# A change to a kernel

A Trainium2 kernel in Tile. Each change is traced through the code before it is run; then its result is given, and at the end why.

## The inputs

From the reference program:

~~~python
D_MODEL = 1024
BATCH = 1
SEQ = 512
DEPTH = 1
ATTN_GROUPS = ((128, 1), (512, 4), (2048, 16))
N_ATTN_GROUPS = len(ATTN_GROUPS)
HEADS_PER_GROUP = 6
ATTN_HEADS = N_ATTN_GROUPS * HEADS_PER_GROUP
HEAD_DIM = 64
ATTN_WIDTH = ATTN_HEADS * HEAD_DIM
ATTN_OUT_WIDTH = HEADS_PER_GROUP * HEAD_DIM
REL_BUCKETS = 32
REL_MAX_DISTANCE = 2048
POOL_WINDOWS = (2, 4, 8, 16)
POOL_WIDTH = D_MODEL
POOL_GROUP = POOL_WIDTH // len(POOL_WINDOWS)
SSD_INNER = D_MODEL
SSD_HEAD_DIM = 64
SSD_HEADS = SSD_INNER // SSD_HEAD_DIM
SSD_GROUPS = 2
SSD_STATE = 128
SSD_CONV = 4
SSD_CHUNK = 128
SSD_XBC = SSD_INNER + 2 * SSD_GROUPS * SSD_STATE
D_FF = 2816
FFN_CONV = 3
N_BRANCH = 3
NORM_EPS = 1e-6
IN_SPLIT_SIZES = (ATTN_WIDTH, ATTN_WIDTH, ATTN_WIDTH, POOL_WIDTH, SSD_INNER, SSD_XBC, SSD_HEADS, N_BRANCH * D_MODEL)
IN_WIDTH = sum(IN_SPLIT_SIZES)
kernel_name = "hybrid_gated_dilattn_pool_ssd_trunk"
~~~

The reference program's inputs, by name, type and shape:

~~~text
x: float32 [1, 512, 1024]
rel_bias: float32 [32, 18]
ln1_g: float32 [1, 1024]
w_in: float32 [1, 1024, 10128]
b_gate: float32 [1, 3072]
w_a: float32 [1, 384, 1024]
pool_w: float32 [1, 4, 256, 256]
pool_scale: float32 [1, 1024]
w_b: float32 [1, 1024, 1024]
ssd_conv_w: float32 [1, 4, 1536]
ssd_conv_b: float32 [1, 1536]
ssd_dt_bias: float32 [1, 16]
ssd_a_log: float32 [1, 16]
ssd_d: float32 [1, 16]
ssd_norm_w: float32 [1, 1024]
w_c: float32 [1, 1024, 1024]
w_o: float32 [1, 1024, 1024]
ln2_g: float32 [1, 1024]
ffn_w_up: float32 [1, 1024, 5632]
ffn_conv_w: float32 [1, 3, 5632]
ffn_conv_b: float32 [1, 5632]
ffn_w_down: float32 [1, 2816, 1024]
final_g: float32 [1024]
~~~

## The kernel

This version passes the check below.

~~~python
import math
from contextlib import ExitStack
import numpy as np
import concourse.bass as bass
import concourse.tile as tile
from concourse import mybir
from concourse._compat import with_exitstack
F32 = mybir.dt.float32
F32R = mybir.dt.float32r
AF = mybir.ActivationFunctionType
OP = mybir.AluOpType
AX = mybir.AxisListType
P = 128
S = 512
D = 1024
KD = D // P
EPS = 1e-6
HEADS = 6
DH = 64
AW = 1152
GROUPS = ((128, 1), (512, 4), (2048, 16))
BUCKETS = 32
MAXDIST = 2048
NEG = -1e30
SH = 16
DFF = 2816
KF = DFF // P
C_Q, C_K, C_V = 0, AW, 2 * AW
C_POOL = 3 * AW
C_Z = C_POOL + D
C_XBC = C_Z + D
C_DT = C_XBC + 1536
C_GATE = C_DT + SH
R_OFF = (0, 384, 640)
R_LEN = (384, 256, 256)
R_ALL = 896
STEPS = (1, 1, 4)
def _bucket(dist):
    half = BUCKETS // 2
    if dist < half:
        return dist
    large = half + int(math.log(dist / half) / math.log(MAXDIST / half) * (BUCKETS - half))
    return min(large, BUCKETS - 1)
def _constants():
    eye = np.eye(P, dtype=np.float32)
    tri = np.triu(np.ones((P, P), np.float32))
    hot = np.zeros((BUCKETS + 1, R_ALL), np.float32)
    for (window, dil), off, n, zero, step in zip(GROUPS, R_OFF, R_LEN, (255, 127, 127), STEPS):
        for j in range(n):
            rel = (zero - j) // step
            if (zero - j) % step == 0 and 0 <= rel <= window // dil:
                hot[_bucket(rel * dil), off + j] = 1.0
            else:
                hot[BUCKETS, off + j] = NEG
    ramp = np.ones((4, 16), np.float32)
    for g in range(4):
        w = 2 << g
        for t in range(w):
            ramp[g, t] = w / (t + 1.0)
    return {"c_eye": eye, "c_tri": tri, "c_hot": hot, "c_ramp": ramp}
class Job:
    def __init__(self, parts, k, c, body):
        self.parts, self.k, self.c, self.body = parts, k, c, body
        self.raw = self.split = None
        self.late = self.short = False
@with_exitstack
def trunk(ctx: ExitStack, tc, out, x, rel_bias, ln1_g, w_in, b_gate, w_a, pool_w, pool_scale, w_b,
          ssd_conv_w, ssd_conv_b, ssd_dt_bias, ssd_a_log, ssd_d, ssd_norm_w, w_c, w_o, ln2_g,
          ffn_w_up, ffn_conv_w, ffn_conv_b, ffn_w_down, final_g, c_eye, c_tri, c_hot, c_ramp):
    nc = tc.nc
    act, dve, pool, pe, sp = nc.scalar, nc.vector, nc.gpsimd, nc.tensor, nc.sync
    x, w_in, w_a, w_b, w_c, w_o = x[0], w_in[0], w_a[0], w_b[0], w_c[0], w_o[0]
    w_up, w_down = ffn_w_up[0], ffn_w_down[0]
    out = out[0]
    cpool = ctx.enter_context(tc.tile_pool(name="const", bufs=1))
    rows = ctx.enter_context(tc.tile_pool(name="rows", bufs=1))
    wraw = ctx.enter_context(tc.tile_pool(name="wraw", bufs=2))
    wspl = ctx.enter_context(tc.tile_pool(name="wspl", bufs=2))
    upool = ctx.enter_context(tc.tile_pool(name="upool", bufs=1))
    big = ctx.enter_context(tc.tile_pool(name="big", bufs=NBIG))
    alp = ctx.enter_context(tc.tile_pool(name="alp", bufs=6))
    ypool = ctx.enter_context(tc.tile_pool(name="ypool", bufs=2))
    tiny = ctx.enter_context(tc.tile_pool(name="tiny", bufs=8))
    psum = ctx.enter_context(tc.tile_pool(name="psum", bufs=4, space=bass.MemoryType.PSUM))
    dram = ctx.enter_context(tc.tile_pool(name="dram", bufs=1, space=bass.MemoryType.DRAM))
    if ORDERED:
        ctx.enter_context(tc.manual_schedule(engines=ORDERED))
    def T(name, dt=F32, shape=(P, S)):
        return big.tile(list(shape), dt, name=name, tag="t")
    def A(name):
        return alp.tile([P, S], F32, name=name, tag="al")
    def MM(name):
        return psum.tile([P, S], F32, name=name, tag="mm")
    def SM(name):
        return psum.tile([P, S], F32, name=name, tag="sm")
    def small(name, shape, dt=F32):
        return tiny.tile(list(shape), dt, name=name, tag="tiny")
    eye = cpool.tile([P, P], F32, name="eye")
    tri = cpool.tile([P, P], F32, name="tri")
    ones = cpool.tile([P, P], F32, name="ones")
    waiting, running = [], []
    second = []
    def flush():
        while second:
            second.pop(0)()
    def step():
        flush()
        for it in list(running):
            try:
                next(it)
            except StopIteration:
                running.remove(it)
        if waiting:
            it = waiting.pop(0)
            running.append(it)
            try:
                next(it)
            except StopIteration:
                running.remove(it)
    def after(n, it):
        for _ in range(n):
            yield
        yield from it
    def finish():
        while waiting or running:
            step()
    def fetch(job, cuts=1):
        raw = job.raw = wraw.tile([P, job.k, job.c], F32, name="raw", tag="raw")
        at = 0
        for src in job.parts:
            n = src.shape[-1] // cuts
            for i in range(cuts):
                sp.dma_start(raw[:, :, at:at + n], src[:, :, i * n:(i + 1) * n])
                at += n
    def split(job, cuts=1, later=False, eng=None, halves=False):
        k, c = job.k, job.c
        h = wspl.tile([P, k, c], F32R, name="wh", tag="wh")
        l = wspl.tile([P, k, c], F32R, name="wl", tag="wl")
        w = c // cuts
        job.split = h, l
        def high(i):
            o = slice(i * w, (i + 1) * w)
            act.copy(h[:, :, o], job.raw[:, :, o])
        def low(i):
            o = slice(i * w, (i + 1) * w)
            (eng or dve).tensor_tensor(l[:, :, o], job.raw[:, :, o], h[:, :, o].bitcast(F32),
                                       OP.subtract)
        def lows():
            for i in range(cuts):
                low(i)
                yield
        if halves:
            high(0)
            low(0)
            second.append(lambda: (high(1), low(1)))
            return
        for i in range(cuts):
            high(i)
        if later:
            return lows()
        for _ in lows():
            pass
    def wsrc(w, k0, k1, c0, c1):
        return w[k0 * P:k1 * P, c0:c1].rearrange("(k p) c -> p k c", p=P)
    def mm3(ps, wh, wl, xh, xl, ks, first=True, last=True, flip=False):
        n, total = 0, 3 * len(ks)
        for a, b in ((wh, xh), (wh, xl), (wl, xh)):
            for k in ks:
                l, r = (b(k), a(k)) if flip else (a(k), b(k))
                pe.matmul(ps, l, r, start=first and n == 0, stop=last and n == total - 1)
                n += 1
    def chunk_a(ps, ws, j, xh, xl, ks, lo=0, hi=S, k0=0):
        wh, wl = ws
        mm3(ps[:, lo:hi], lambda k: wh[:, k0 + k, j * P:(j + 1) * P],
            lambda k: wl[:, k0 + k, j * P:(j + 1) * P],
            lambda k: xh(k)[:, lo:hi], lambda k: xl(k)[:, lo:hi], ks)
    def jobs_a(w, c0, count, xh, xl, nk, evac, width=256):
        per = width // P
        for i in range(0, count, per):
            def body(ws, i=i):
                for j in range(per):
                    ps = MM("pa")
                    chunk_a(ps, ws, j, xh, xl, range(nk))
                    evac(i + j, ps)
                    if nk > 4 or j % 2:
                        step()
            yield Job([wsrc(w, 0, nk, c0 + i * P, c0 + i * P + width)], nk, width, body)
    def jobs_b(parts_of, c, xh, xl, nk, evac, kstep=4, mk=None, blocks=range(4), tail=0,
               turn_over=False):
        acc = {}
        starts = list(range(0, nk, kstep))
        held = []
        def use(k0, k1, ws, tb):
            wh, wl = ws
            mm3(acc[tb][:, :c], lambda k: wh[:, k - k0, :], lambda k: wl[:, k - k0, :],
                lambda k: xh(k, tb), lambda k: xl(k, tb), range(k0, k1),
                k0 == 0, k1 == nk, flip=True)
        for n, k0 in enumerate(starts):
            k1 = min(nk, k0 + kstep)
            def body(ws, n=n, k0=k0, k1=k1):
                if n == 0:
                    for tb in blocks:
                        acc[tb] = (mk or MM)("pb")
                late = n >= len(starts) - tail
                if late:
                    held.append((k0, k1, ws))
                if late and n < len(starts) - 1:
                    return
                for tb in blocks:
                    for a in (held if late else [(k0, k1, ws)]):
                        use(*a, tb)
                    if k1 == nk:
                        evac(tb, acc[tb])
                    if tb % 2:
                        step()
            job = Job(parts_of(k0, k1), k1 - k0, c, body)
            job.short = len(blocks) < 4
            if turn_over and n == len(starts) - 1:
                job.late = True
                def body(ws, job=job, inner=body):
                    late_split.append(job.prepare(later=True))
                    inner(ws)
                job.body = body
            yield job
    def rstd_of(ss, cols, n):
        sq, v, r, t, r2 = (small(nme, [P, cols]) for nme in ("sq", "v", "r", "rt", "r2"))
        dve.tensor_scalar(v, ss, 1.0 / n, EPS, OP.mult, OP.add)
        act.activation(sq, v, AF.Sqrt)
        dve.reciprocal(r, sq)
        if cols == 1:
            dve.scalar_tensor_tensor(t, r, v, r, OP.mult, OP.mult)
        else:
            dve.tensor_mul(t, r, r)
            dve.tensor_mul(t, t, v)
        dve.tensor_scalar(t, t, -0.5, 1.5, OP.mult, OP.add)
        dve.tensor_mul(r2, t, r)
        return r2
    def squares(eng, src, ss):
        junk = T("junk")
        if eng is act:
            act.activation(junk, src, AF.Square, accum_out=ss)
        else:
            dve.scalar_tensor_tensor(junk, src, 1.0, src, OP.mult, OP.mult, accum_out=ss)
    def grow(src):
        g = rows.tile([P, D], F32, name="grow", tag="grow")
        sp.dma_start(g, src.partition_broadcast(P))
        return g
    def norm_turn(us, uh, ul, tb):
        for h in range(2):
            ps = SM("uT")
            for j in range(4):
                pe.transpose(ps[:, j * P:(j + 1) * P], us[h][:, j * P:(j + 1) * P], eye)
            pv = ps.rearrange("p (j t) -> p j t", j=4)
            hh = uh[:, 4 * h:4 * h + 4, tb * P:(tb + 1) * P]
            act.copy(hh, pv)
            dve.tensor_sub(ul[:, 4 * h:4 * h + 4, tb * P:(tb + 1) * P], pv, hh.bitcast(F32))
    def norm_early(t, g):
        ss, v0, xg = small("ss", [P, 1]), cpool.tile([P, 1], F32, name=f"v0_{len(V0)}"), T("xg")
        squares(act, t, ss)
        dve.tensor_scalar(v0, ss, 1.0 / D, EPS, OP.mult, OP.add)
        pool.tensor_tensor(xg, t, g[:, :S], OP.mult)
        V0.append(v0)
        return v0, xg
    def norm_late(t, g, v0, outs):
        ss, v, sq, r, rt = (small(n, [P, 1]) for n in ("ss", "v", "sq", "r", "rt"))
        squares(act, t, ss)
        xg = T("xg")
        dve.tensor_tensor(xg, t, g[:, S:], OP.mult)
        dve.scalar_tensor_tensor(v, ss, 1.0 / D, v0, OP.mult, OP.add)
        act.activation(sq, v, AF.Sqrt)
        yield xg
        dve.reciprocal(r, sq)
        dve.scalar_tensor_tensor(rt, r, v, r, OP.mult, OP.mult)
        dve.tensor_scalar(rt, rt, -0.5, 1.5, OP.mult, OP.add)
        for o, src in outs(xg):
            dve.tensor_scalar(o, src, r, rt, OP.mult, OP.mult)
    V0 = []
    uh = upool.tile([P, KD, S], F32R, name="uh", tag="uh")
    ul = upool.tile([P, KD, S], F32R, name="ul", tag="ul")
    def uhk(k):
        return uh[:, k, :]
    def ulk(k):
        return ul[:, k, :]
    def columns(specs, name):
        total = sum(n for _, n in specs)
        r = T(name + "r")
        c = cpool.tile([P, total], F32, name=name)
        at, offs = 0, []
        for src, n in specs:
            sp.dma_start(r[at:at + n, :P], src)
            offs.append(at)
            at += n
        def turn():
            ps = SM(name + "p")
            pe.transpose(ps[:, :total], r[:total, :P], eye[:total, :total])
            dve.tensor_copy(c, ps[:, :total])
        return c, offs, turn
    bias = []
    def bias_rows():
        relb, hot = T("relb"), [T(f"hot{i}") for i in range(2)]
        dve.memset(relb[:, :18], 1.0)
        sp.dma_start(relb[:BUCKETS, :18], rel_bias)
        sp.dma_start(hot[0][:BUCKETS + 1, :S], c_hot[:, :S])
        sp.dma_start(hot[1][:BUCKETS + 1, :R_ALL - S], c_hot[:, S:])
        def part(tiles, lo, n):
            i = lo // S
            return tiles[i][:, lo - i * S:lo - i * S + n]
        def rows():
            rv = [T(f"rv{i}") for i in range(2)]
            rd = dram.tile([HEADS, R_ALL], F32, name="rdram")
            ps_r = [SM("psr0"), SM("psr1")]
            for g, (off, n) in enumerate(zip(R_OFF, R_LEN)):
                lo = off
                while lo < off + n:
                    m = min(off + n, (lo // S + 1) * S) - lo
                    pe.matmul(part(ps_r, lo, m)[:HEADS], relb[:BUCKETS + 1, 6 * g:6 * g + 6],
                              part(hot, lo, m)[:BUCKETS + 1], start=True, stop=True)
                    lo += m
            for i in range(2):
                m = (S, R_ALL - S)[i]
                dve.tensor_copy(rv[i][:HEADS, :m], ps_r[i][:HEADS, :m])
                sp.dma_start(rd[:, i * S:i * S + m], rv[i][:HEADS, :m])
            for i in range(6):
                b = T(f"b{i}")
                spans = ((0, 256, 0),) if i < 3 else ((1, P, 0), (2, P, 256))
                for g, width, at in spans:
                    src = bass.AP(tensor=rd.tensor, offset=rd.offset + R_OFF[g] + 2 * (i % 3) * R_ALL,
                                  ap=[[1, P], [R_ALL, 2], [1, width]])
                    sp.dma_start(b[:, at:at + 2 * width].rearrange("p (h c) -> p h c", h=2), src)
                bias.append(b)
            return
            yield
        return rows
    def bias_of(g, h):
        if g == 0:
            return bias[h // 2][:, (h % 2) * 256:(h % 2) * 256 + 256]
        o = 256 * (g - 1) + (h % 2) * P
        return bias[3 + h // 2][:, o:o + P]
    def perm(ap, g):
        return ap if g == 0 else ap.rearrange("p (j r) -> p r j", r=4)
    def grouped(ap, g):
        return ap.rearrange("p (r j) -> p r j", r=4)[:, :, ::-1]
    def blocked(ap, g):
        return ap.rearrange("p (r j) -> p r j", r=4) if g == 0 else perm(ap, g)
    def plain(ap, g):
        return ap if g == 0 else ap.rearrange("p (r j) -> p r j", r=4)
    dtr = cpool.tile([P, 4, SH], F32, name="dtr")
    V, QK, OT, NM, LS = {}, {}, {}, {}, {}
    def v_jobs(g):
        extra = SH if g == 0 else 0
        def parts(k0, k1):
            c = C_V + 384 * g
            r = [wsrc(w_in, k0, k1, c, c + 384)]
            if extra:
                r.append(wsrc(w_in, k0, k1, C_DT, C_DT + SH))
            return r
        def evac(tb, ps):
            t = T(f"v{g}")
            (act.copy if tb % 2 else dve.tensor_copy)(t[:, :384], ps[:, :384])
            if extra:
                dve.tensor_copy(dtr[:, tb, :], ps[:, 384:400])
            if g == 0:
                V[g, tb] = t
                return
            if tb == 0:
                for n in range(4):
                    V[g, n] = T(f"vr{g}")
            for n in range(4):
                sp.dma_start(V[g, n][32 * tb:32 * tb + 32, :384], t[n:P:4, :384])
        return jobs_b(parts, 384 + extra, lambda k, tb: uh[:, k, tb * P:(tb + 1) * P],
                      lambda k, tb: ul[:, k, tb * P:(tb + 1) * P], KD, evac)
    def qk_jobs(g):
        for i in range(3):
            def body(ws, i=i):
                for j, which in enumerate("qk"):
                    ps = MM("pqk")
                    chunk_a(ps, ws, j, uhk, ulk, range(KD))
                    t = T(f"{which}{g}")
                    if which == "q":
                        act.mul(grouped(t, g), blocked(ps, g), 0.125)
                    else:
                        dve.tensor_copy(plain(t, g), perm(ps, g))
                    QK[which, g, i] = t
                    step()
            cq, ck = C_Q + 384 * g + i * P, C_K + 384 * g + i * P
            yield Job([wsrc(w_in, 0, KD, cq, cq + P), wsrc(w_in, 0, KD, ck, ck + P)], KD, 256, body)
    def attend(g):
        nm = cpool.tile([P, 4, HEADS], F32, name=f"nm{g}")
        ls = cpool.tile([P, 4, HEADS], F32, name=f"ls{g}")
        if g == 0:
            banks = [[(1, 0, 2), (2, 1, 2)], [(3, 2, 2), (0, 0, 1)]]
        else:
            banks = [[(n, n, 1) for n in range(4)]]
        outs, probs, scores = {}, {}, {}
        def item(h, nb, bank):
            c, hh = h // 2, h % 2
            b = bias_of(g, h)
            off, spans = 0, []
            for n, kb, w in bank:
                spans.append((n, kb, w, off))
                off += w * P
            if hh == 0:
                q, k = QK["q", g, c], QK["k", g, c]
                pss = [SM("ps"), SM("ps")]
                for n, kb, w, o in spans:
                    for i in range(2):
                        r = slice(DH * i, DH * i + DH)
                        pe.matmul(pss[i][:, o:o + w * P], q[r, n * P:(n + 1) * P],
                                  k[r, kb * P:(kb + w) * P], start=True, stop=True)
                scores[c, nb] = pss
            ps = scores[c, nb][hh]
            total = off
            sb = T("sb")
            if g == 0 and total == 384:
                dve.tensor_tensor(sb[:, :256], ps[:, :256], b, OP.add)
                dve.tensor_tensor(sb[:, 256:384], ps[:, 256:384], b[:, P:], OP.add)
                for n, kb, w, off in spans:
                    dve.tensor_reduce(nm[:, n, h:h + 1], sb[:, off:off + w * P],
                                      AX.X, OP.max, negate=True)
            else:
                n = len(bank)
                dve.tensor_tensor(sb.rearrange("p (n c) -> p n c", n=n),
                                  ps.rearrange("p (n c) -> p n c", n=n),
                                  b.unsqueeze(1).to_broadcast([P, n, S // n]), OP.add)
                n0 = bank[0][0]
                dve.tensor_reduce(nm[:, n0:n0 + n, h], sb.rearrange("p (n c) -> p n c", n=n),
                                  AX.X, OP.max, negate=True)
            for n, kb, w, off in spans:
                act.activation(sb[:, off:off + w * P], sb[:, off:off + w * P], AF.Exp,
                               bias=nm[:, n, h:h + 1], accum_out=ls[:, n, h:h + 1])
            yield
            yield
            pt = SM("pt")
            for o in range(0, total, P):
                pe.transpose(pt[:, o:o + P], sb[:, o:o + P], eye)
            (act.copy if h % 2 else dve.tensor_copy)(sb[:, :total], pt[:, :total])
            probs[h, nb] = sb
            if h % 2 == 0:
                return
            yield
            if c not in outs:
                outs[c] = SM("po")
            po = outs[c]
            for n, kb, w, off in spans:
                for i in range(w):
                    for hh in range(2):
                        pe.matmul(po[DH * hh:DH * hh + DH, n * P:(n + 1) * P],
                                  V[g, kb + i][:, (2 * c + hh) * DH:(2 * c + hh + 1) * DH],
                                  probs[2 * c + hh, nb][:, off + i * P:off + (i + 1) * P],
                                  start=i == 0, stop=i == w - 1)
            if nb == len(banks) - 1:
                o = T(f"o{g}")
                act.copy(blocked(o, g), grouped(po, g))
                OT[g, c] = o
        def stats():
            for src, store, nme in ((nm, NM, "nmT"), (ls, LS, "lsT")):
                ps = SM("pst")
                for n in range(4):
                    pe.transpose(ps[:HEADS, n * P:(n + 1) * P], src[:, n, :], eye)
                t = T(nme)
                dve.tensor_copy(blocked(t[:HEADS], g), grouped(ps[:HEADS], g))
                store[g] = t
            return
            yield
        for c in range(3):
            for nb, bank in enumerate(banks):
                for hh in range(2):
                    waiting.append(item(2 * c + hh, nb, bank))
        waiting.append(after(2, stats()))
    AO = []
    def combine():
        mm, den, tmp = T("mmin"), T("den"), T("dtmp")
        yield
        dve.tensor_tensor(mm[:HEADS], NM[0][:HEADS], NM[1][:HEADS], OP.min)
        dve.tensor_tensor(mm[:HEADS], mm[:HEADS], NM[2][:HEADS], OP.min)
        for g in range(3):
            n = NM[g][:HEADS]
            dve.tensor_tensor(n, mm[:HEADS], n, OP.subtract)
            act.activation(n, n, AF.Exp)
        yield
        for g in range(3):
            n, l = NM[g][:HEADS], LS[g][:HEADS]
            dve.tensor_tensor(tmp[:HEADS] if g else den[:HEADS], n, l, OP.mult)
            if g:
                dve.tensor_tensor(den[:HEADS], den[:HEADS], tmp[:HEADS], OP.add)
        yield
        dve.reciprocal(tmp[:HEADS], den[:HEADS])
        wd = dram.tile([3, HEADS, S], F32, name="wd")
        for g in range(3):
            n = NM[g][:HEADS]
            pool.tensor_tensor(n, n, tmp[:HEADS], OP.mult)
            sp.dma_start(wd[g], n)
        yield
        for c in range(3):
            for g in range(3):
                wb = T("wb")
                for hh in range(2):
                    sp.dma_start(wb[DH * hh:DH * hh + DH, :],
                                 wd[g, 2 * c + hh, :].partition_broadcast(DH))
                pool.tensor_tensor(OT[g, c], OT[g, c], wb, OP.mult)
                if (3 * c + g) % 2:
                    yield
    def split_o(c):
        for g in (1, 2):
            dve.tensor_tensor(OT[0, c], OT[0, c], OT[g, c], OP.add)
        ah, al = T("ah", F32R), T("al", F32R)
        act.copy(ah, OT[0, c])
        AO.append((ah, al))
        yield
        dve.tensor_sub(al, OT[0, c], ah.bitcast(F32))
    ramp = cpool.tile([P, 4, 16], F32, name="ramp")
    DP, YB = {}, {}
    def pool_evac(m, ps):
        g = m // 2
        w = 2 << g
        u = T("pu")
        act.copy(u, ps)
        cur, sh = u, 1
        while sh < w:
            nxt = T("psw")
            pool.tensor_tensor(nxt[:, sh:], cur[:, sh:], cur[:, :S - sh], OP.add)
            pool.tensor_copy(nxt[:, :sh], cur[:, :sh])
            cur, sh = nxt, sh * 2
        pool.tensor_tensor(cur[:, :w], cur[:, :w], ramp[:, g, :w], OP.mult)
        def later():
            yield
            d = T("pd")
            dve.scalar_tensor_tensor(d, cur, 1.0 / w, u, OP.mult, OP.subtract)
            dh, dl = T("pdh", F32R), T("pdl", F32R)
            act.copy(dh, d)
            dve.tensor_sub(dl, d, dh.bitcast(F32))
            DP[m] = (dh, dl)
        running.append(later())
    def pool_out_job():
        def body(ws):
            for m in range(8):
                g, j = m // 2, m % 2
                ps = MM("ppw")
                chunk_a(ps, ws, j, lambda k: DP[2 * g + k][0], lambda k: DP[2 * g + k][1], range(2),
                        k0=2 * g)
                yh, yl = T("ybh", F32R), T("ybl", F32R)
                sc = col[:, o_ps + m:o_ps + m + 1]
                act.mul(yh, ps, sc)
                dve.scalar_tensor_tensor(yl, ps, sc, yh.bitcast(F32), OP.mult, OP.subtract)
                YB[m] = (yh, yl)
                if m % 4 == 3:
                    step()
        yield Job([pool_w[0].rearrange("g (k p) d -> p (g k) d", p=P)], 8, 256, body)
    XS, YT, Y = {}, {}, {}
    def xbc_evac(m, ps):
        if m < 8:
            if m % 4 == 0:
                Y[m // 4] = ypool.tile([P, 4, S], F32, name="xs", tag="xs")
            t = Y[m // 4][:, m % 4, :]
        else:
            t = T("xcv")
        act.activation(t, ps, AF.Identity, bias=col[:, o_cb + m:o_cb + m + 1],
                       scale=col[:, o_cw + 36 + m:o_cw + 36 + m + 1])
        for k in range(3):
            sh = 3 - k
            dve.scalar_tensor_tensor(t[:, sh:], ps[:, :S - sh],
                                     col[:, o_cw + 12 * k + m:o_cw + 12 * k + m + 1],
                                     t[:, sh:], OP.mult, OP.add)
        XS[m] = t
    n16 = 4 * SH
    cst = {}
    def ssd_prep():
        f = lambda nme: cst.setdefault(nme, cpool.tile([P, n16], F32, name=nme))
        b16 = cpool.tile([P, 2, SH], F32, name="b16")
        for i, src in enumerate((ssd_dt_bias, ssd_a_log)):
            sp.dma_start(b16[:, i, :], src[0].partition_broadcast(P))
        dr, gr = T("dr"), T("gr")
        sp.dma_start(dr[:8, S - 2:], ssd_d[0].rearrange("(c h) -> c h", h=2))
        sp.dma_start(gr[:8, :P], ssd_norm_w[0].rearrange("(c p) -> c p", p=P))
        yield
        dve.tensor_copy(dr[:8, :P].rearrange("p (h d) -> p h d", h=2),
                        dr[:8, S - 2:].unsqueeze(2).to_broadcast([8, 2, DH]))
        dgc = cst["dgc"] = cpool.tile([P, 16], F32, name="dgc")
        v4 = lambda t: t.rearrange("p (a b) -> p a b", a=4)
        bc = lambda i: b16[:, i, :].unsqueeze(1).to_broadcast([P, 4, SH])
        xx, t, u, s, zz, dtv, a = (f(nme) for nme in ("dtx", "dtt", "dtu", "dts", "dtz", "dtv", "dta"))
        dve.tensor_tensor(v4(xx), dtr, bc(0), OP.add)
        dve.scalar_tensor_tensor(t, xx, -1.0, xx, OP.mult, OP.max)
        act.activation(t, t, AF.Exp, scale=-1.0)
        act.activation(b16[:, 1, :], b16[:, 1, :], AF.Exp)
        yield
        dve.tensor_scalar(u, t, 2.0, None, OP.add)
        dve.reciprocal(u, u)
        dve.tensor_mul(s, t, u)
        dve.tensor_mul(zz, s, s)
        dve.tensor_scalar(u, zz, 2.0 / 17, 2.0 / 15, OP.mult, OP.add)
        for d in (13, 11, 9, 7, 5, 3, 1):
            dve.tensor_mul(u, u, zz)
            dve.tensor_scalar(u, u, 2.0 / d, None, OP.add)
        dve.tensor_mul(u, u, s)
        dve.scalar_tensor_tensor(dtv, xx, 0.0, u, OP.max, OP.add)
        dve.scalar_tensor_tensor(v4(a), v4(dtv), -1.0, bc(1), OP.mult, OP.mult)
        yield
        yield
        ps = SM("pcs")
        pe.matmul(ps[:, :n16], tri, a, start=True, stop=True)
        pe.matmul(ps[:, n16:2 * n16], ones, a, start=True, stop=True)
        for i, r in enumerate((dr, gr)):
            pe.transpose(ps[:, 2 * n16 + 8 * i:2 * n16 + 8 * i + 8], r[:8, :P], eye[:8, :8])
        dve.tensor_copy(dgc, ps[:, 2 * n16:2 * n16 + 16])
        acs, tot, dec = (f(nme) for nme in ("acs", "tot", "dec"))
        dve.tensor_copy(acs, ps[:, :n16])
        dve.tensor_copy(tot, ps[:, n16:2 * n16])
        dve.tensor_tensor(dec, tot, acs, OP.subtract)
        act.activation(dec, dec, AF.Exp)
        act.activation(tot, tot, AF.Exp)
        yield
        pt = SM("pact")
        for c in range(4):
            pe.transpose(pt[:SH, c * P:(c + 1) * P], acs[:, c * SH:(c + 1) * SH], eye)
        at, et = T("acst"), T("east")
        dve.tensor_copy(at[:SH], pt[:SH])
        ad = cst["ad"] = dram.tile([SH, S], F32, name="ad")
        sp.dma_start(ad, at[:SH])
        act.activation(et[:SH], pt[:SH], AF.Exp)
        ed = cst["ed"] = dram.tile([SH, S], F32, name="ed")
        sp.dma_start(ed, et[:SH])
    def hb(t, c, h0, n=8):
        return t[:, c * SH + h0:c * SH + h0 + n].unsqueeze(2).to_broadcast([P, n, DH])
    def h3(t):
        return t.rearrange("p (h d) -> p h d", h=8)
    btok, prev, done = {}, {}, set()
    def btok_item(gi):
        ps = SM("pbt")
        for c in range(4):
            pe.transpose(ps[:, c * P:(c + 1) * P], XS[8 + gi][:, c * P:(c + 1) * P], eye)
        t = btok[gi] = T("btok")
        act.copy(t, ps)
        return
        yield
    def ssd_item(c, gi):
        cs = slice(c * P, (c + 1) * P)
        dtv, acs, dec, tot, ad, ed = (cst[n] for n in ("dtv", "acs", "dec", "tot", "ad", "ed"))
        als = []
        for q in range(2):
            al = A("al")
            h0 = 8 * gi + 4 * q
            sp.dma_start(al.rearrange("p (h l) -> p h l", h=4), ad[h0:h0 + 4, cs].partition_broadcast(P))
            als.append(al)
        if c:
            ea = T("ea")
            for i in range(2):
                h0 = 8 * gi + i
                sp.dma_start(ea[DH * i:DH * i + DH].rearrange("p (j l) -> p j l", j=4),
                             ed[h0:h0 + 8 - i:2, cs].partition_broadcast(DH))
        ps = SM("pxs")
        for j in range(4):
            pe.transpose(ps[:, j * P:(j + 1) * P], XS[4 * gi + j][:, cs], eye)
        xc = T("xc")
        dve.tensor_tensor(h3(xc), h3(ps), hb(dtv, c, 8 * gi), OP.mult)
        y = Y[gi][:, :, cs]
        pcb = SM("pcb")
        pe.matmul(pcb[:, :P], XS[8 + gi][:, cs], XS[10 + gi][:, cs], start=True, stop=True)
        cbt = T("cbt", F32, (P, P))
        dve.tensor_tensor(cbt, pcb[:, :P], tri, OP.mult)
        if c < 3:
            xd = T("xd")
            pool.tensor_tensor(h3(xd), h3(xc), hb(dec, c, 8 * gi), OP.mult)
        yield
        for q in range(2):
            a3 = als[q].rearrange("p (h l) -> p h l", h=4)
            for j in range(4):
                i = c * SH + 8 * gi + 4 * q + j
                dve.tensor_scalar(a3[:, j, :], a3[:, j, :], acs[:, i:i + 1], 0.0, OP.subtract, OP.min)
            act.activation(als[q], als[q], AF.Exp)
        yield
        for q in range(2):
            a3 = als[q].rearrange("p (h l) -> p h l", h=4)
            dve.tensor_tensor(a3, a3, cbt.unsqueeze(1).to_broadcast([P, 4, P]), OP.mult)
        yield
        if c and c < 3:
            nw = T("st")
            pool.tensor_tensor(h3(nw), h3(prev[gi]), hb(tot, c, 8 * gi), OP.mult)
        yield
        py = SM("py")
        for j in range(4):
            for i in range(2):
                o, lo = (2 * j + i) * DH, (2 * j + i) % 4 * P
                pe.matmul(py[DH * i:DH * i + DH, j * P:(j + 1) * P], xc[:, o:o + DH],
                          als[j // 2][:, lo:lo + P], start=True, stop=True)
        by_j = lambda t: t.rearrange("p (j l) -> p j l", j=4)
        if c:
            po = SM("pyo")
            for j in range(4):
                pe.matmul(po[:, j * P:(j + 1) * P], prev[gi][:, j * P:(j + 1) * P], XS[10 + gi][:, cs],
                          start=True, stop=True)
            dve.tensor_tensor(ea, po, ea, OP.mult)
            dve.tensor_tensor(ea, ea, py, OP.add)
        for j in range(4):
            m = 4 * gi + j
            dve.scalar_tensor_tensor(y[:, j, :], y[:, j, :], cst["dgc"][:, m:m + 1],
                                     by_j(ea if c else py)[:, j, :], OP.mult, OP.add)
        done.add((c, gi))
        if c < 3:
            pst = SM("pst")
            pe.matmul(pst, btok[gi][:, cs], xd, start=True, stop=True)
            if c == 0:
                nw = T("st")
                act.copy(nw, pst)
            else:
                dve.tensor_tensor(nw, nw, pst, OP.add)
            prev[gi] = nw
    def ssd_start():
        for m in (8, 9, 0, 1, 2, 3, 10, 4, 5, 6, 7, 11):
            act.activation(XS[m], XS[m], AF.Silu)
        for gi in range(2):
            waiting.append(btok_item(gi))
        for c, gi, gap in SSD_ORDER:
            waiting.append(ssd_item(c, gi))
            for _ in range(gap):
                waiting.append(iter(()))
        for c in range(3):
            waiting.append(split_o(c))
    SQ = {0: [], 1: []}
    def z_jobs(gi):
        def evac(j, ps):
            t = T("zs")
            act.activation(t, ps, AF.Silu)
            running.append(gated(gi, j, t))
        return jobs_a(w_in, C_Z + S * gi, 4, uhk, ulk, KD, evac)
    def gated(gi, j, z):
        yield
        while (3, gi) not in done:
            yield
        y = Y[gi][:, j, :]
        dve.tensor_tensor(y, y, z, OP.mult)
        sq = T("sq")
        act.activation(sq, y, AF.Square)
        yield
        SQ[gi].append(sq)
        if len(SQ[gi]) > 1:
            (dve if len(SQ[gi]) == 4 else pool).tensor_tensor(SQ[gi][0], SQ[gi][0], sq, OP.add)
    def y_norm(gi):
        while len(SQ[gi]) < 4:
            yield
        yield
        ps = SM("pss")
        for tb in range(4):
            pe.matmul(ps[:, tb:tb + 1], SQ[gi][0][:, tb * P:(tb + 1) * P], ones[:, :1],
                      start=True, stop=True)
        r = rstd_of(ps[:, :4], 4, S)
        dg = T("dg")
        dve.tensor_tensor(dg.rearrange("p (b t) -> p b t", b=4), eye.unsqueeze(1).to_broadcast([P, 4, P]),
                          r.unsqueeze(2).to_broadcast([P, 4, P]), OP.mult)
        yield
        ps = SM("prb")
        pe.matmul(ps, ones, dg, start=True, stop=True)
        for j in range(4):
            y, m = Y[gi][:, j, :], 4 * gi + j
            dve.scalar_tensor_tensor(y, y, cst["dgc"][:, 8 + m:9 + m], ps, OP.mult, OP.mult)
            yh, yl = T("yth", F32R), T("ytl", F32R)
            act.copy(yh, y)
            YT[m] = (yh, yl)
            if j % 2:
                yield
                for q in (m - 1, m):
                    dve.tensor_sub(YT[q][1], Y[gi][:, q % 4, :], YT[q][0].bitcast(F32))
    MG, MH, SG = {}, {}, {}
    def gate_jobs(b, lo=0, hi=8):
        def evac(m, ps):
            s = SG[b, lo + m] = T("sg")
            o = o_bg + 8 * b + lo + m
            act.activation(s, ps, AF.Sigmoid, bias=col[:, o:o + 1])
        return jobs_a(w_in, C_GATE + b * D + lo * P, hi - lo, uhk, ulk, KD, evac)
    def branch_jobs(b, w, parts, nk, last=False):
        def evac(m, ps):
            s = SG[b, m]
            dve.tensor_tensor(s, s, ps, OP.mult)
            if m not in MG:
                MG[m] = s
                return
            (dve if last else pool).tensor_tensor(MG[m], MG[m], s, OP.add)
            if last:
                h, l = T("mgh", F32R), T("mgl", F32R)
                act.copy(h, MG[m])
                dve.tensor_sub(l, MG[m], h.bitcast(F32))
                MH[m] = (h, l)
        return jobs_a(w, 0, 8, lambda k: parts[k][0], lambda k: parts[k][1], nk, evac,
                      width=256 if nk > 4 else 512)
    X1 = {}
    nxt = {}
    late, late_split = [], []
    def load_x1():
        nxt["g2"] = grow(ln2_g[0])
        for tb in range(4):
            for h in range(2):
                t = X1[tb, h] = T("x1")
                sp.dma_start(t, x[tb * P:(tb + 1) * P, h * S:(h + 1) * S])
    def wo_jobs(pair, h):
        def evac(tb, ps):
            t = X1[tb, h]
            dve.tensor_tensor(t, t, ps, OP.add)
            if h == 0:
                nxt[tb] = norm_early(t, nxt["g2"])
                return
            if "uh" not in nxt:
                nxt["uh"] = upool.tile([P, KD, S], F32R, name="uh2", tag="uh")
                nxt["ul"] = upool.tile([P, KD, S], F32R, name="ul2", tag="ul")
            v0, xg0 = nxt[tb]
            us = [T("u0"), T("u1")]
            it = norm_late(t, nxt["g2"], v0, lambda xg1: ((us[0], xg0), (us[1], xg1)))
            next(it)
            def rest():
                next(it, None)
                yield
                norm_turn(us, nxt["uh"], nxt["ul"], tb)
            if pair == 0:
                r = rest()
                next(r)
                running.append(after(1, r))
            elif tb == 2:
                r2 = rest()
                next(r2)
                late.append(r2)
            else:
                late.append(rest())
                late_split.pop(0)()
        return jobs_b(lambda k0, k1: [wsrc(w_o, k0, k1, h * S, h * S + S)], S,
                      lambda k, tb: MH[k][0][:, tb * P:(tb + 1) * P],
                      lambda k, tb: MH[k][1][:, tb * P:(tb + 1) * P], KD, evac,
                      blocks=(2 * pair, 2 * pair + 1), turn_over=pair == 1 and h == 1)
    ACTS = {}
    wide = []
    ff = {}
    def ff_cols():
        ff["c0"], (ff["w0"],), t0 = columns([
            (ffn_conv_w[0].rearrange("k (c p) -> (k c) p", p=P)[0:128], 128)], "fcol0")
        ff["c1"], (ff["w1"], ff["b"]), t1 = columns([
            (ffn_conv_w[0].rearrange("k (c p) -> (k c) p", p=P)[128:132], 4),
            (ffn_conv_b[0].rearrange("(c p) -> c p", p=P), 44)], "fcol1")
        def turn():
            yield
            yield
            t0()
            t1()
        running.append(turn())
    def fw(k, m):
        i = 44 * k + m
        return ff["c0"][:, i:i + 1] if i < 128 else ff["c1"][:, i - 128:i - 127]
    HC = {}
    def up_evac(m, ps):
        t = HC[m] = T("hc")
        act.activation(t, ps, AF.Identity, bias=ff["c1"][:, ff["b"] + m:ff["b"] + m + 1], scale=fw(2, m))
        for k in range(2):
            sh = 2 - k
            dve.scalar_tensor_tensor(t[:, sh:], ps[:, :S - sh], fw(k, m), t[:, sh:], OP.mult, OP.add)
        if m < KF:
            act.activation(t, t, AF.Silu)
            return
        a = HC[m - KF]
        pool.tensor_tensor(a, a, t, OP.mult)
        def later():
            yield
            k = m - KF
            if k == 0:
                wide.extend(ypool.tile([P, 4, S], F32R, name=n, tag="xs") for n in ("fh", "fl"))
            h, l = (t[:, k, :] for t in wide) if k < 4 else (T("fh", F32R), T("fl", F32R))
            act.copy(h, a)
            dve.tensor_sub(l, a, h.bitcast(F32))
            ACTS[k] = (h, l)
        running.append(later())
    def up_jobs():
        held = []
        def opening(job, half):
            def body(ws):
                uh2, ul2 = nxt["uh"], nxt["ul"]
                low = job.prepare(later=True) if half == 0 else None
                if half == 0:
                    next(late[1])
                pss = [MM("pu") for _ in range(2)]
                def product(a, b, i):
                    for j in range(2):
                        for k in range(KD):
                            pe.matmul(pss[j][:, :256], a[:, k, j * P:(j + 1) * P], b[:, k, :256],
                                      start=i + k == 0, stop=i == 2 and k == KD - 1)
                product(ws[0], uh2, 0)
                product(ws[0], ul2, 1)
                next(late.pop(0), None)
                if low:
                    low()
                product(ws[1], uh2, 2)
                for j in range(2):
                    held.append((ws, j, pss[j], KF * half + j))
                if half == 0:
                    return
                for n, (ws_, j, ps, m) in enumerate(held):
                    chunk_a(ps, ws_, j, lambda k: uh2[:, k, :], lambda k: ul2[:, k, :], range(KD), 256, S)
                    if n == 1:
                        job.prepare()
                    up_evac(m, ps)
                    step()
            return body
        for p in range(KF // 2):
            for half in range(2):
                def body(ws, p=p, half=half):
                    uh2, ul2 = nxt["uh"], nxt["ul"]
                    for j in range(2):
                        ps = MM("pu")
                        chunk_a(ps, ws, j, lambda k: uh2[:, k, :], lambda k: ul2[:, k, :], range(KD))
                        up_evac(KF * half + 2 * p + j, ps)
                        step()
                c = half * DFF + p * 256
                job = Job([wsrc(w_up, 0, KD, c, c + 256)], KD, 256, body)
                if p == 0:
                    job.late = True
                    job.body = opening(job, half)
                yield job
    fin = {}
    def down_jobs(h):
        def evac(tb, ps):
            t = X1[tb, h]
            dve.tensor_tensor(t, t, ps, OP.add)
            if h == 0:
                fin[tb] = norm_early(t, fin["g"])
                return
            v0, xg0 = fin[tb]
            for _ in norm_late(t, fin["g"], v0, lambda xg1: ((xg1, xg1), (xg0, xg0))):
                xg1 = _
            for i, o in ((1, xg1), (0, xg0)):
                sp.dma_start(out[tb * P:(tb + 1) * P, i * S:(i + 1) * S], o)
        return jobs_b(lambda k0, k1: [wsrc(w_down, k0, k1, h * S, h * S + S)], S,
                      lambda k, tb: ACTS[k][0][:, tb * P:(tb + 1) * P],
                      lambda k, tb: ACTS[k][1][:, tb * P:(tb + 1) * P], KF, evac,
                      mk=(MM, SM)[h], tail=2 if h else 0)
    class Call:
        def __init__(self, fn):
            self.fn = fn
    def program():
        yield from jobs_a(w_in, C_POOL, 8, uhk, ulk, KD, pool_evac)
        yield Call(lambda: waiting.append(rows_of_bias()))
        yield from gate_jobs(1)
        yield from pool_out_job()
        yield from branch_jobs(1, w_b, YB, 8)
        for g in range(3):
            yield from v_jobs(g)
            yield from qk_jobs(g)
            yield Call(lambda g=g: attend(g))
            if g == 0:
                yield Call(lambda: waiting.insert(5, ssd_prep()))
        yield Call(lambda: waiting.append(combine()))
        yield from jobs_a(w_in, C_XBC, 12, uhk, ulk, KD, xbc_evac)
        for i, job in enumerate(gate_jobs(0)):
            if i == 0:
                job.body = lambda ws, inner=job.body: (ssd_start(), inner(ws))
            yield job
        many = {"a": branch_jobs(0, w_a, AO, 3), "g": gate_jobs(2),
                "Z": z_jobs(0), "z": z_jobs(1)}
        for token in MIX:
            if token in many:
                yield next(many[token])
            else:
                yield Call(lambda i=int(token): waiting.append(y_norm(i)))
        yield Call(finish)
        yield from branch_jobs(2, w_c, YT, 8, last=True)
        yield Call(load_x1)
        for pair in range(2):
            for h in range(2):
                yield from wo_jobs(pair, h)
            if pair == 0:
                yield Call(ff_cols)
        yield from up_jobs()
        yield Call(lambda: fin.setdefault("g", grow(final_g)))
        yield Call(finish)
        yield from down_jobs(0)
        yield from down_jobs(1)
    jobs = list(program())
    weights = [j for j in jobs if isinstance(j, Job)]
    xin, warm = {}, small("warm", [P, 1])
    dve.memset(ones, 1.0)
    dve.memset(warm, 1.0)
    act.activation(warm, warm, AF.Sqrt)
    first = [MM("pa") for _ in range(4)]
    def warm_up(n):
        for i in range(n):
            pe.matmul(first[3][:, :P], ones, ones, start=True, stop=True)
    def load_x(tb):
        for h in range(2):
            t = xin[tb, h] = T("xin")
            sp.dma_start(t, x[tb * P:(tb + 1) * P, h * S:(h + 1) * S])
    load_x(0)
    g8, g1 = T("g8"), cpool.tile([P, KD], F32, name="g1")
    sp.dma_start(g8[:KD, :P], ln1_g[0].rearrange("(k p) -> k p", p=P))
    sp.dma_start(eye, c_eye)
    load_x(1)
    fetch(weights[0], 2)
    fetch(weights[1])
    load_x(2)
    load_x(3)
    sp.dma_start(ramp, c_ramp.partition_broadcast(P))
    col, (o_cw, o_cb, o_bg, o_ps), turn = columns([
        (ssd_conv_w[0].rearrange("k (c p) -> (k c) p", p=P), 48),
        (ssd_conv_b[0].rearrange("(c p) -> c p", p=P), 12),
        (b_gate[0].rearrange("(c p) -> c p", p=P), 24),
        (pool_scale[0].rearrange("(c p) -> c p", p=P), 8)], "col")
    sp.dma_start(tri, c_tri)
    rows_of_bias = bias_rows()
    def row_squares(tb, ss, n=1, eng=dve):
        for i in range(n):
            squares(act, xin[tb + i, 0], ss[:, i:i + 1])
            squares(eng, xin[tb + i, 1], ss[:, n + i:n + i + 1])
        dve.tensor_tensor(ss[:, :n], ss[:, :n], ss[:, n:2 * n], OP.add)
        return ss[:, :n]
    def x_block(tb, k):
        return xin[tb, k // 4][:, (k % 4) * P:(k % 4 + 1) * P]
    def turned(k, lo, ps):
        hh = uh[:, k, lo:lo + 256]
        act.mul(hh, ps, g1[:, k:k + 1])
        dve.scalar_tensor_tensor(ul[:, k, lo:lo + 256], ps, g1[:, k:k + 1], hh.bitcast(F32),
                                 OP.mult, OP.subtract)
    def begin(n, lo, hi, between=lambda early: None):
        wh, wl = weights[n].split
        order = [(wh, uh, 0)]
        for k in range(1, KD):
            order += [(wh, uh, k), (wh, ul, k - 1)]
        order.append((wh, ul, KD - 1))
        for part in (order, [(wl, uh, k) for k in range(KD)]):
            for a, b, k in part:
                for j in range(2):
                    pe.matmul(first[2 * n + j][:, lo:hi], a[:, k, j * P:(j + 1) * P], b[:, k, lo:hi],
                              start=a is wh and b is uh and k == 0, stop=a is wl and k == KD - 1)
            between(part is order)
        if hi == S:
            for j in range(2):
                pool_evac(2 * n + j, first[2 * n + j])
                step()
    warm_up(WARM)
    diag = [T("diag") for _ in range(2)]
    banks = [SM("uT") for _ in range(4)]
    def bank(k):
        return banks[k % 4][:, (k // 4) * 256:(k // 4) * 256 + 256]
    def turn_scale(tb, k):
        pe.matmul(bank(k)[:, tb * P:(tb + 1) * P], x_block(tb, k), diag[tb][:, :P], start=True, stop=True)
    for tb in range(2):
        r = rstd_of(row_squares(tb, small("ss", [P, 2]), eng=(dve, act)[tb]), 1, D)
        dve.tensor_scalar(diag[tb][:, :P], eye, r, None, OP.mult)
        if tb == 0:
            for k in range(KD):
                turn_scale(0, k)
    pe.transpose(first[2][:, :KD], g8[:KD, :P], eye[:KD, :KD])
    dve.tensor_copy(g1, first[2][:, :KD])
    split(weights[0], 2, eng=pool)
    for k in range(KD):
        turn_scale(1, k % 2 * 4 + k // 2)
    for k in range(KD):
        turned(k, 0, bank(k))
    low = split(weights[1], 2, later=True)
    ss = row_squares(2, small("ss", [P, 4]), 2)
    next(low)
    r = rstd_of(ss, 2, D)
    for tb in (2, 3):
        for h in range(2):
            t = xin[tb, h]
            if h:
                dve.tensor_scalar(t, t, r[:, tb - 2:tb - 1], None, OP.mult)
            else:
                act.mul(t, t, r[:, tb - 2:tb - 1])
    next(low)
    begin(0, 0, 256)
    def turns(early):
        if not early:
            return
        for k in range(4):
            banks[k] = SM("uT")
        for k in range(KD):
            for tb in range(2):
                pe.transpose(bank(k)[:, tb * P:(tb + 1) * P], x_block(2 + tb, k), eye)
        for k in range(KD):
            turned(k, 256, bank(k))
    begin(1, 0, 256, turns)
    turn()
    fetch(weights[2])
    fetch(weights[3])
    begin(0, 256, S)
    split(weights[2])
    begin(1, 256, S)
    n = 0
    for job in jobs:
        if not isinstance(job, Job):
            job.fn()
            continue
        flush()
        if n >= 2:
            def prepare(n=n, later=False):
                low = None
                if n + 1 < len(weights) and weights[n + 1].split is None:
                    if later or weights[n].short or not HALVES[0] <= n < HALVES[1]:
                        low = split(weights[n + 1], later=True)
                    else:
                        split(weights[n + 1], 2, halves=True)
                def rest():
                    for _ in low or ():
                        pass
                    for m in (n + 2, n + 3):
                        if m < len(weights) and weights[m].raw is None:
                            fetch(weights[m])
                if later:
                    return rest
                rest()
            if job.late:
                job.prepare = prepare
            else:
                prepare()
            job.body(job.split)
        n += 1
    finish()
from concourse.engine_type import EngineType
ORDERED = {EngineType.PE, EngineType.Activation, EngineType.DVE, EngineType.Pool}
NBIG = 52
HALVES = 0, 34
MIX = "gggZZ0zzg1aa"
SSD_ORDER = ((0, 0, 1), (1, 0, 1), (0, 1, 1), (2, 0, 1), (1, 1, 1), (3, 0, 1), (2, 1, 1), (3, 1, 1))
WARM = 12
_INS = ['x', 'rel_bias', 'ln1_g', 'w_in', 'b_gate', 'w_a', 'pool_w', 'pool_scale', 'w_b',
        'ssd_conv_w', 'ssd_conv_b', 'ssd_dt_bias', 'ssd_a_log', 'ssd_d', 'ssd_norm_w', 'w_c',
        'w_o', 'ln2_g', 'ffn_w_up', 'ffn_conv_w', 'ffn_conv_b', 'ffn_w_down', 'final_g']
def kernel(**inputs):
    import concourse.bacc as _bacc
    from concourse.bass_utils import run_bass_kernel_spmd as _run
    nc = _bacc.Bacc("TRN2", target_bir_lowering=False, num_devices=1, dynamic_dma_scratch_size=1024)
    arrays, args = {}, {}
    def put(name, a):
        a = np.ascontiguousarray(a)
        arrays[f"in_{name}_dram"] = a
        args[name] = nc.dram_tensor(f"in_{name}_dram", a.shape, mybir.dt.from_np(a.dtype),
                                    kind="ExternalInput").ap()
    for name in _INS:
        put(name, inputs[name])
    for name, a in _constants().items():
        put(name, a)
    o = nc.dram_tensor("out_0_dram", (1, S, D), F32, kind="ExternalOutput").ap()
    with tile.TileContext(nc) as tc:
        trunk(tc, o, **args)
    r = _run(nc, [arrays], core_ids=[0])
    return r.results[0]["out_0_dram"]
~~~

## The check

Each version is built for the chip and then run in the instruction-level simulator with its race detector on. The run must end, and the outputs must be finite and agree with the reference within bounds. A version can fail by a data race, a semaphore race, a deadlock, NaN or inf, wrong values, a read of memory that it has not written, or a refusal by the build. The simulator fills memory that was never written with NaN and refuses most reads of bytes that still belong to an earlier tile. Tile gives a tile its slot at its first write; tiles of one tag take their slots in the order in which the code first writes them, while other ready work may be reordered; a deadlock over slots is found when the kernel is built.

## Change 1, to the kernel above

~~~diff
--- before.py
+++ after.py
@@ -99,6 +99,14 @@
     tri = cpool.tile([P, P], F32, name="tri")
     ones = cpool.tile([P, P], F32, name="ones")
     waiting, running = [], []
+    FREE = ()
+    def fill(items):
+        for it in items:
+            at = next((i for i, w in enumerate(waiting) if w is FREE), None)
+            if at is None:
+                waiting.append(it)
+            else:
+                waiting[at] = it
     second = []
     def flush():
         while second:
@@ -111,7 +119,7 @@
             except StopIteration:
                 running.remove(it)
         if waiting:
-            it = waiting.pop(0)
+            it = iter(waiting.pop(0))
             running.append(it)
             try:
                 next(it)
@@ -462,11 +470,8 @@
                 store[g] = t
             return
             yield
-        for c in range(3):
-            for nb, bank in enumerate(banks):
-                for hh in range(2):
-                    waiting.append(item(2 * c + hh, nb, bank))
-        waiting.append(after(2, stats()))
+        fill([item(2 * c + hh, nb, bank) for c in range(3) for nb, bank in enumerate(banks)
+              for hh in range(2)] + [after(2, stats())])
     AO = []
     def combine():
         mm, den, tmp = T("mmin"), T("den"), T("dtmp")
@@ -713,9 +718,7 @@
         for c, gi, gap in SSD_ORDER:
             waiting.append(ssd_item(c, gi))
             for _ in range(gap):
-                waiting.append(iter(()))
-        for c in range(3):
-            waiting.append(split_o(c))
+                waiting.append(FREE)
     SQ = {0: [], 1: []}
     def z_jobs(gi):
         def evac(j, ps):
@@ -942,12 +945,11 @@
             yield Call(lambda g=g: attend(g))
             if g == 0:
                 yield Call(lambda: waiting.insert(5, ssd_prep()))
-        yield Call(lambda: waiting.append(combine()))
-        yield from jobs_a(w_in, C_XBC, 12, uhk, ulk, KD, xbc_evac)
-        for i, job in enumerate(gate_jobs(0)):
-            if i == 0:
-                job.body = lambda ws, inner=job.body: (ssd_start(), inner(ws))
-            yield job
+            if g == 1:
+                yield from jobs_a(w_in, C_XBC, 12, uhk, ulk, KD, xbc_evac)
+                yield Call(ssd_start)
+        yield Call(lambda: fill([after(2, combine())] + [after(9, split_o(c)) for c in range(3)]))
+        yield from gate_jobs(0)
         many = {"a": branch_jobs(0, w_a, AO, 3), "g": gate_jobs(2),
                 "Z": z_jobs(0), "z": z_jobs(1)}
         for token in MIX:
@@ -1112,7 +1114,7 @@
 ORDERED = {EngineType.PE, EngineType.Activation, EngineType.DVE, EngineType.Pool}
 NBIG = 52
 HALVES = 0, 34
-MIX = "gggZZ0zzg1aa"
+MIX = "ZZ0zz1ggggaa"
 SSD_ORDER = ((0, 0, 1), (1, 0, 1), (0, 1, 1), (2, 0, 1), (1, 1, 1), (3, 0, 1), (2, 1, 1), (3, 1, 1))
 WARM = 12
 _INS = ['x', 'rel_bias', 'ln1_g', 'w_in', 'b_gate', 'w_a', 'pool_w', 'pool_scale', 'w_b',
~~~

### Trace

1. The diff, hunk by hunk.
 - `FREE = ()` and `fill` are new: they place generators in `waiting`, and no memory is touched.
 - `step` now uses `iter(waiting.pop(0))`.
 - `attend` queues through `fill` instead of appending.
 - `ssd_start` leaves `FREE` gaps and no longer queues `split_o`.
 - `program` runs the XBC jobs and `ssd_start` after group 1. It queues `after(2, combine())` and three `after(9, split_o(c))` after group 2, then runs the gate 0 jobs.
 - `MIX` becomes "ZZ0zz1ggggaa".
 - No tag, shape or bank changes. Lifetimes of tag "t" (52 slots) and the program order of generator parts do.

2. `fill` and `step`. Could a generator be lost? `w is FREE` matches only the shared empty tuple; generators are not it. `iter(())` ends at its first `next`, so `running.remove(it)` takes it out. `iter` of a generator is itself. This hunk closes.

3. Steps up to `ssd_start`. A `v_jobs` body steps on `tb % 2`, so two bodies give 4 steps; `qk_jobs` gives 3 × 2 = 6. `attend(0)` queues 12 items and stats, and `waiting.insert(5, ssd_prep())` makes 14. Group 1's ten steps pop ten, leaving 4. `attend(1)` adds 7 and makes 11. The XBC jobs have 12 chunks with nk = 8, hence 12 steps, so `waiting` is empty when `ssd_start` runs. `ssd_prep` is popped at group 1's sixth step, and its sixth `next`, which creates `ad` and `ed`, falls on XBC step 1. All `cst` entries therefore exist before the first `ssd_item`.

4. `ssd_start` queues 2 `btok_item` entries and 8 items with 8 gaps, 18 in all. Group 2's ten steps pop btok0, btok1, (0,0), gap, (1,0), gap, (0,1), gap, (2,0), gap. Left are (1,1), F, (3,0), F, (2,1), F, (3,1), F. `attend(2)` fills four gaps with i0 to i3 and appends i4, i5 and stats. The second `fill` finds no gap and appends combine and three splits. The queue has 15 entries. Numbering steps from the first gate 0 chunk: s1 (1,1), s2 i0, s3 (3,0), s4 i1, s5 (2,1), s6 i2, s7 (3,1), s8 i3, s9 i4, s10 i5, s11 stats, s12 combine, s13 to s15 the splits.

5. Is `prev[gi]` written before its reads? An item reads it at its fourth `next` and sets it at its fifth. (0,0), popped at group step 3, sets it at 7; (1,0), popped at 5, reads at 8. (1,0) sets at 9; (2,0) reads at 12. (0,1), popped at 7, sets at 11, which is s1; (1,1) reads at s4. (1,1) sets at s5; (2,1) reads at s8. (2,0) sets at s3 and (3,0) reads at s7; (2,1) sets at s9 and (3,1) reads at s11. All are in order.

6. Does `combine` see its inputs? Stats is popped at s11 with two extra yields, so it runs at s13. i5 has its last part at s13 and writes `OT[2, 2]` there. Combine is popped at s12 and runs its parts from s14: minima at s15, den at s16, `wd` at s17, then products 0–1 at s18, 2–3 at s19, 4–5 at s20, 6–7 at s21 and 8 at s22. Combine precedes the splits in `running`, so the split of c = 0 at s22 follows its products. This place closes.

7. Slots of tag "t", near s2: SG 2, V 4, QK 6, OT 6, NM and LS 4, bias 3, MG 8, XS 4, btok 2, prev 2, which is 41. Add about 4 each for (2,0) and (1,1) and one `sb`: 50 of 52. At s3 item (2,0) ends and `XS[8]` and `btok[0]` go, so the count falls. It is narrow, but this hand count shows no cycle.

8. The gating and norms. (3,0) is done at s7, before the Z chunks at s9. (3,1) is done at s11, before the z chunks at s13. `y_norm(0)` is popped at s16 and `y_norm(1)` at s17. Both end under `Call(finish)`, before `branch_jobs(2, ...)` reads YT. No fault lies here.

9. Is `AO` complete when `aa` begins? Steps before it: gate 0 gives 8, ZZ 4, zz 4, gggg 8, total 24. The body of the first "a" job has nk = 3, so `if nk > 4 or j % 2: step()` gives no step until j = 1 has been multiplied. s25 thus comes after two chunks.
   `after(9, ...)` spends nine `next` calls on yields, and the tenth enters `split_o`. c = 0, popped at s13, enters at s22; c = 1, popped at s14, enters at s23; c = 2, popped at s15, enters at s24.

10. What does the entry write? `split_o` does the additions, `act.copy(ah, OT[0, c])`, `AO.append((ah, al))`, and then `yield`. The line `dve.tensor_sub(al, OT[0, c], ah.bitcast(F32))` runs at the following step. For c = 0 that is s23, for c = 1 s24, for c = 2 s25. At s24 `AO` has three pairs, so indexing raises no error, but the third `al` has no write yet.

11. The reader. The first "a" body at j = 0 calls `chunk_a(ps, ws, j, xh, xl, range(nk))`. `mm3` takes (wh, xh), (wh, xl), (wl, xh); in the second pass, k = 2 reads `parts[2][1]`, the third `al`. That matmul is written before the subtraction; j = 1 repeats it. Does anything advance generators in between? `flush()` runs only `second` entries (weight splits), and `prepare` splits and fetches weights. Neither calls `step`. Tracking by access history orders a read against earlier writes, and here there is none.

12. Check against the former order. There `ssd_start` queued 21 entries at the start of gate 0. The splits were popped at 19, 20 and 21, their `al` writes came at 20, 21 and 22, and `aa` began after 24 steps. The same counting leaves that version two steps to spare, so the count agrees with the passing code, and the new order is one step short.

13. Forecast. The SSD chain, combine and the norms keep their order, and the slot count is tight without a shown cycle. The certain fault, on every schedule, is the third `al`: the first w_a chunk reads a tile that nothing has written, since its write comes one step later in program order. A tile has a slot only from its first write, so that read finds memory that is unwritten or belongs to another tile. How the builder treats such a read is not printed; a refusal at build is the lesser alternative.

Verdict before the run: it reads memory that it has not written, or goes out of bounds (chance of passing: 5 in 100).

### Result

The version read memory that it had not written, or went out of bounds.

~~~text
RuntimeError: Attempt to read data for sbuf tensor al_4735 (id: 518) accessed memory that's potentially conflicting with
  - o0_2027 (line 89, id: 243)
~~~

## Trying a fix

Steps 9 to 11 found this: `al_4735` is an `al` of `split_o`, since `o0_2027` shares its tag "t", and the third is the one read before its write. A repair must bring that subtraction from s25 to s24; shortening the delay keeps the new order.

~~~diff
--- before.py
+++ after.py
@@ -949,5 +949,5 @@
                 yield from jobs_a(w_in, C_XBC, 12, uhk, ulk, KD, xbc_evac)
                 yield Call(ssd_start)
-        yield Call(lambda: fill([after(2, combine())] + [after(9, split_o(c)) for c in range(3)]))
+        yield Call(lambda: fill([after(2, combine())] + [after(8, split_o(c)) for c in range(3)]))
         yield from gate_jobs(0)
         many = {"a": branch_jobs(0, w_a, AO, 3), "g": gate_jobs(2),
~~~

With eight yields the splits enter at s21, s22 and s23 and subtract at s22, s23 and s24, before the first w_a chunk. Their products end at s19, s20 and s22, so each addition still follows them. The lower `OT` tiles go one step sooner, and a count of tag "t" near s22 gives about 45 of 52. The remaining risk is a second fault beyond the failing read, which the first run never reached. Chance of passing: 88 in 100.

The patched version passed the check.

The pass confirms that eight yields bring the third `al` write ahead of its first read and that tag "t" still has room. It cures the fault and keeps the rest of the change. A further step before the first w_a job would also have put the write ahead of the read, so moving the subtraction to s24 was not the only repair. It leaves no step to spare: the last `al` is written at s24, and the first w_a chunk follows. The patched version was not run on a chip. No other place needs mending.

## Why change 1 failed

The rule is that a read waits only for writes emitted before it; by the check's text a tile has its slot only from its first write. Earlier, the splits' places in the queue kept two steps between the last `al` and w_a. The values would be wrong on a chip too (not run): the Trainium skill's architecture page says engines synchronise only through semaphores, and with no earlier subtract to wait for, the matmul would multiply foreign bytes.

The trace in hindsight. The forecast of the failing run was right. Steps 9 to 11 decided it, and step 12's margin for the former order recounts correctly, 22 against 24.

Step 5 is too wide in "An item reads it at its fourth `next`". That holds for c = 1 and 2; `if c and c < 3:` leaves out c = 3, so (3,0) and (3,1) read `prev[gi]` at their fifth, which is where the step's own s7 and s11 put them. The order it finds stands.

Step 8 is false in "Both end under `Call(finish)`". `SQ[0]` is full at s14 and `SQ[1]` at s18, so `y_norm(0)` ends at s20 and `y_norm(1)` at s22, within gggg. This is harmless.

Step 7's slot total rested on a rough "about 4 each". The first run ended in a refused read, not a slot deadlock, and the patched version's pass bears out that 52 slots suffice. Step 13's lesser alternative, a refusal at build, did not occur.

To carry over. When generator work is requeued behind fixed delays, count the scheduler step of each tile's last write, including parts after a `yield`, against the first job that reads it. An entry already in the list, such as `AO`, does not show that both its tiles are written.
